# A change to a kernel

A Trainium2 kernel in raw Bass. Each change is traced through the code before it is run; then its result is given, and at the end why.

## The inputs

From the reference program:

~~~python
D_MODEL = 1024
BATCH = 1
SEQ = 256
DEPTH = 4
N_MIXERS = 3
BLOCK = 128
ROPE_THETA = 10000.0
NORM_EPS = 1e-6
A_HEADS = 8
A_HEAD_DIM = D_MODEL // (2 * A_HEADS)
A_V_DIM = 2 * A_HEAD_DIM
A_IN = 4 * A_HEADS * A_HEAD_DIM + A_HEADS * A_V_DIM
B_HEADS = 16
B_HEAD_DIM = D_MODEL // B_HEADS
B_IN = 3 * B_HEADS * B_HEAD_DIM
C_HEADS = 16
C_KV_HEADS = 2
C_GROUP = C_HEADS // C_KV_HEADS
C_HEAD_DIM = 64
WINDOW = 128
C_IN = (C_HEADS + 2 * C_KV_HEADS) * C_HEAD_DIM
ROPE_DIM = 64
FFN_HIDDEN = -(-8 * D_MODEL // (3 * 256)) * 256
N_A = (DEPTH + 2) // 3
N_B = (DEPTH + 1) // 3
N_C = DEPTH // 3
DEPTH_2 = 1
PLE_DIM = 256
HEAD_DIM = 64
ATTN_WIDTH = D_MODEL // 2
ATTN_HEADS = ATTN_WIDTH // HEAD_DIM
SSM_WIDTH = D_MODEL - ATTN_WIDTH
SSM_GROUP = 16
SSM_GROUPS = SSM_WIDTH // SSM_GROUP
SSM_STATE = 64
MIX_WIDTH = ATTN_WIDTH + SSM_WIDTH
IN_WIDTH = 4 * ATTN_WIDTH + 2 * SSM_WIDTH
DILATED_CONFIGS = ((128, 1), (512, 4), (2048, 16))
BLOCK_Q = 128
EPS = 1e-6
DT_MIN = 1e-3
def setup_inputs(seed=0):
    out = dict(first_inputs(seed))
    for name, value in second_inputs(seed + 1).items():
        if name != "x":
            out[name + "_2"] = value
    return out
def setup_inputs(seed=0):
    import zlib
    import numpy as np
    out = dict(_drawn_inputs(seed))
    spreads = {}
    factors = {'c_sinks': 3.933,
     'mix_norm_2': 8.0,
     'q_norm_2': 8.0,
     'k_norm_2': 8.0,
     'lambda_re_2': 64.0,
     'lambda_im_2': 64.0,
     'log_dt_2': 64.0,
     'b_re_2': 64.0,
     'b_im_2': 64.0,
     'c_re_2': 64.0,
     'c_im_2': 64.0,
     'w_glu_2': 4.431,
     'b_glu_2': 64.0,
     'ple_norm_2': 64.0,
     'p_2': 2.914,
     'w_ple_gate_2': 4.347,
     'w_ple_proj_2': 2.92}
    for name, (base, spread) in spreads.items():
        noise = np.random.default_rng([zlib.crc32(name.encode()), seed]).standard_normal(out[name].shape)
        drawn = base * np.exp(spread * noise) if base else spread * noise
        out[name] = __import__('jax').numpy.asarray(drawn.astype(out[name].dtype))
    for name, factor in factors.items():
        out[name] = (out[name] * factor).astype(out[name].dtype)
    return out
~~~

## The kernel

This version passes the check below. Parts that the changes do not touch are left out, as marked.

~~~python
import math
from contextlib import ExitStack
import numpy as np
import concourse.bass as bass
from concourse import mybir
F32 = mybir.dt.float32
F32R = mybir.dt.float32r
I32 = mybir.dt.int32
ALU = mybir.AluOpType
ACT = mybir.ActivationFunctionType
AX = mybir.AxisListType.X
P = 128
TOK = 256
M = TOK // P
D = 1024
KT = D // P
HALF = 32
HD = 64
# ... lines 19 to 21 left out
RING = 3
# ... lines 23 to 34 left out
CONSTS = {}
def constants():
# ... lines 37 to 45 left out
    parts = [
        ("ident", np.eye(P)),
# ... lines 48 to 52 left out
        ("window", np.concatenate([np.where(j > i, 0.0, NEG), causal, causal], 1)),
        ("dilated", np.concatenate([share, share[:, P:]], 1)),
    ]
    at = 0
    for name, a in parts:
        CONSTS[name] = (at, at + a.shape[1])
        at += a.shape[1]
    return np.ascontiguousarray(np.concatenate([a for _, a in parts], 1).astype(np.float32))
constants()
N_CONST = CONSTS["window"][0]
MAP = 384
MASKS = ("window", "dilated")
MIXER = {
# ... lines 66 to 68 left out
    "window": dict(cols=1280, chunks=[("v", "rope_kv"), ("v", "rope"), ("v", "rope"), ("v", "rope"), ("v", "rope")], pairs=8),
}
MIXER["dilated"] = dict(cols=3072, pairs=4)
LAYERS = ["diff", "stick", "window", "diff"]
# ... lines 73 to 75 left out
D_SLOT = {3: (0,), 4: (1, 2), 5: (3,), 6: (4,), 7: (5,), 8: (6, 7)}
D_TURNED = (2, 2, 4, 4, 7, 7, 8, 8)
D_SIDE = (2, 7)
# ... lines 79 to 90 stand in the diff
        n = min(512, cols - c)
        kt = UNIT // n
        out.append([(c, n, k, kt) for k in range(0, KT, kt)])
    return out
def in_chunks(kind):
    if kind == "window":
# ... lines 97 to 104 left out
def weight_units():
    out = []
    for li, kind in enumerate(LAYERS):
# ... lines 108 to 119 left out
def build(nc, a, out, layers=DEPTH):
    ctx = ExitStack()
    with ctx:
        def sb(name, shape, dt=F32):
            return ctx.enter_context(nc.sbuf_tensor(name, shape, dt))
        def sem(name):
            return ctx.enter_context(nc.semaphore(name))
# ... lines 127 to 130 left out
        tok = sb("tok", [P, M, D])
        xt_head = sb("xt_head", [P, KT, TOK], F32R)
# ... lines 133 to 140 left out
        qkv = sb("qkv", [P, M, 3072])
# ... lines 142 to 144 left out
        pr = sb("pr", [P, 2, 768])
# ... lines 146 to 178 left out
        rcp = sb("rcp", [P, 4, 4])
# ... lines 180 to 228 left out
        ps = ctx.enter_context(nc.psum_tensor("ps", [P, 8, 512], F32))
        masks_raw = flat(sc[:, :, :], len(MASKS) * MAP)
        def C(name):
            lo, hi = CONSTS[name]
# ... lines 233 to 245 left out
        unit_used = sem("unit_used")
        evac_v = sem("evac_v")
# ... lines 248 to 251 left out
        turn_used = sem("turn_used")
# ... lines 253 to 263 left out
        xt_ready = sem("xt_ready")
        xt_head_done = sem("xt_head_done")
        xt_rest_done = sem("xt_rest_done")
# ... lines 267 to 280 left out
        m_done = sem("m_done")
        e_done = sem("e_done")
        w_done = sem("w_done")
# ... lines 284 to 289 stand in the diff
        z_cut = sem("z_cut")
        z_log = sem("z_log")
        sp_raw = sem("sp_raw")
# ... lines 293 to 330 left out
        layer_names = LAYERS[:layers]
        inst = [LAYERS[:i].count(k) for i, k in enumerate(LAYERS)]
        w_in = {"diff": a["a_w_in"], "stick": a["b_w_in"], "window": a["c_w_in"]}
        w_out = {"diff": a["a_w_out"], "stick": a["b_w_out"], "window": a["c_w_out"]}
        OUT_UNITS = sum(len(c) for c in col_units(D))
        FFN_UNITS = 3 * NCH
        TOTAL = sum(units_of(k) + OUT_UNITS + FFN_UNITS for k in layer_names) + units_of("dilated") + 1 + OUT_UNITS + 1 + OUT_UNITS
        w_in2, w_out2, w_gate2, w_proj2, w_glu2 = (a[k][0] for k in ("w_in_2", "w_out_2", "w_ple_gate_2", "w_ple_proj_2", "w_glu_2"))
        ADDS = 2 * len(layer_names)
        WEIGHTS = weight_units()
        assert len(WEIGHTS) == TOTAL
        FIRST_RAW = TOTAL - 2 * OUT_UNITS - 2 + PROJ - L_UNITS
# ... lines 343 to 349 stand in the diff
            return t_[:, 4 * (g % 2):4 * (g % 2) + 4, P * (g // 2):P * (g // 2) + P] if by_half else t_[:, 2 * g:2 * g + 2, :]
        def out_unit(c, m):
            return 2 * c + m
# ... lines 353 to 356 left out
        TURNS = sum({"diff": 8, "stick": 8, "window": 5}[k] for k in layer_names) + 9
        GLU_AT = ((4, 0), (5, 0), (7, 0), (7, TOK))
        def glu_bank(j):
            bank, at = GLU_AT[j]
            return ps[:, bank, at:at + TOK]
# ... lines 362 to 366 left out
        def raw(u):
            return qkv[:, 0, 0:UNIT] if u == FIRST_GATE else w_raw[:, u % RING, :]
        def pieces(u):
            row, k0, kt = WEIGHTS[u]
            if row is None:
                return [(slice(1024 * h, 1024 * h + 1024), None, 2) for h in range(2)]
            n = UNIT // kt
            return [(slice(n * t, n * t + n), gain_t[:, k0 + t, row:row + 1], 1 if n == 512 else t % 2) for t in range(kt)]
        def acc_bank(kind, m, c):
            return {"diff": 2 + 2 * m + c, "stick": 2 + m + 2 * c, "window": C_ACC[m, c]}[kind]
# ... lines 377 to 393 left out
        def diff_o(t):
            bank, at = (t // 2, 256 * (t % 2)) if t < 4 else ((0, 256 * (t % 2)) if t < 6 else (1, 0) if t == 6 else (6, 0))
            return ps[:, bank, at:at + 256]
        def diff_xt(g):
            return ps[:, D_XT[g], :].rearrange("p (t c) -> p t c", t=2)
# ... lines 399 to 406 stand in the diff
            return (p_t if t % 4 < 2 else sc)[:, t % 2, :]
        def win_unit(s, m):
            return ps[:, (0, 1, 7, 0, 1)[s], 256 * m:256 * m + 256]
# ... lines 410 to 417 left out
        def cols_of(c):
            return slice(512 * c, 512 * c + 512)
        def heads2(run):
            return run.rearrange("p (c k) -> p c k", c=2)
        spent = [heads2(pr[:, b_, :]) for b_ in range(2)]
        stick_w = [heads2(run) for run in (p_t[:, 0, :], p_t[:, 1, :], sc[:, 0, :], sc[:, 1, :], mix.rearrange("p a b -> p (a b)"))]
        def diagonal(run):
            return run.rearrange("p c (k w) -> p c k w", w=P)[:, :, 0:3:2, :]
        def d_seg(q, c):
            return d_pr[:, 256 * c:256 * c + 256] if q == 1 else d_pr[:, 512 + P * c:512 + P * c + P]
        def seg(t, b, q, c):
            return t[:, b, 256 * c:256 * c + 256] if q == 1 else t[:, b, 512 + P * c:512 + P * c + P]
        @block.sync
        def _(sp):
# ... lines 432 to 435 left out
            def load(u, more, dst1, src1, dst2, src2):
                if u == FIRST_GATE:
                    sp.wait_ge(tok_ready, TOK_PARTS)
                elif u == FIRST_GATE + RING:
                    sp.wait_ge(unit_used, FIRST_GATE - RING + 1)
                elif u >= RING and raw_unit(u - RING):
                    sp.wait_ge(unit_used, u - RING + 1)
                elif u >= RING:
# ... lines 444 to 500 left out
        def _(pool):
# ... lines 502 to 536 left out
            def post_gain(i):
                pool.dma_start(gain[:, :], g[i // 2, 1 + 2 * (i % 2):2 + 2 * (i % 2), :].to_broadcast([P, D])).then_inc(gain_in, 16)
            def s5_loads():
                pool.memset(qkv[:, 0, 1536:2560], 0.0).then_inc(wide_zero, 1)
# ... lines 541 to 558 left out
            pool.dma_start(log_dt, a["log_dt_2"].to_broadcast([P, 2 * TILES])).then_inc(s5_in, 16)
            pool.wait_ge(ident_in, 16)
            pool.wait_ge(masks_in, 16)
            pool.tensor_copy(ident_r[:, :], C("ident"))
# ... lines 563 to 591 left out
            def rope_adds(before):
                for j in (2, 3):
                    for m in range(M):
                        w = cols_of(D_ORDER[j])
                        pool.wait_ge(rope_made, before + M * j + m + 1)
                        pool.tensor_tensor(qkv[:, m, w], qkv[:, m, w], scr_v[:, m, :], ALU.add).then_inc(rope_added, 1)
# ... lines 598 to 615 left out
        def _(act):
# ... lines 617 to 626 left out
            def head(u, more=0, between=None, some=(0, 4)):
                if isinstance(more, int) and more == 0 and u >= TOTAL:
                    return
                s = u % RING
                assert not raw_unit(u)
                if u == FIRST_GATE:
                    act.wait_ge(gate_raw_in, 32)
                else:
                    act.wait_ge(raw_in[s], 32 * (u // RING + (0 if u == FIRST_GATE + RING else 1)) + more * 32)
                if u == FIRST_GATE:
                    act.wait_ge(unit_used, u - 3 * RING + 1)
                elif u >= RING:
                    act.wait_ge(unit_used, u - RING + 1 + more * RING)
                for i, (w, by, count) in enumerate(quarters_of(u, some)[0]):
                    if between and i == 1:
                        between()
                    ins = act.activation(w_head[:, s, w], raw(u)[:, w], ACT.Copy, scale=1.0 if by is None else by)
                    if count:
                        ins.then_inc(head_done, count)
            def entry(by_half, split=None, norm=True, groups=range(4), there=None):
                for g in groups:
                    n["xt"] += 1
                    act.wait_ge(xt_ready, n["xt"])
# ... lines 650 to 655 left out
            def gate_turned(i):
                m, c = GATE_TURNS[i]
                n["xt"] += 1
                act.wait_ge(xt_ready, n["xt"])
# ... lines 660 to 672 left out
            def s5_step_sizes():
                act.wait_ge(s5_in, 16)
                for half in range(2):
                    h_ = slice(64 * half, 64 * half + 64)
# ... lines 677 to 683 left out
                act.activation(V(8), V(6), ACT.Sin).then_inc(s5_a, 1)
            def exps_of(banks, b):
                return [act.activation(seg(pr, b, q, c), banks[:, c, 0:TOK] if q else banks[:, c, TOK:MAP], ACT.Exp, scale=HD ** -0.5,
# ... lines 687 to 692 stand in the diff
                    act.activation(win_turned(i), ps[:, 6, :].rearrange("p (t c) -> p t c", t=2), ACT.Copy).then_inc(turn_used, 1)
# ... lines 694 to 700 stand in the diff
                def exp(t):
                    act.wait_ge(m_done, n["pair"] + t + 1)
                    exps_of(win_s(t), t % 2)
                    act.activation(sink_e[:, t % 2, :], sink_m[:, t % 2, :], ACT.Exp).then_inc(e_done, 1)
                def xt(g):
                    n["xt"] += 1
                    act.wait_ge(xt_ready, n["xt"])
                    act.activation(group(xt_head, g, False), win_xt(g), ACT.Copy).then_inc(xt_head_done, 1)
# ... lines 709 to 718 left out
                head(u + 3 + RING)
                exp(2)
                turned(3)
# ... lines 722 to 732 stand in the diff
                head(u + 5 + RING)
                exp(6)
                spread_out(6)
                exp(7)
                xt(2)
                spread_out(7)
                head(u + 6 + RING, some=(0, 3))
# ... lines 740 to 746 stand in the diff
                squares_of(these[0:2])
                if kind == "ffn":
                    head(u - 2 + RING, some=(0, 2))
# ... lines 750 to 774 left out
            def diff(u, first):
                def chunk_out(j):
                    act.wait_ge(unit_used, u + 2 * j + 2)
                    act.wait_ge(rstd_done, n["rstd"])
                    for m in range(M):
                        last = act.activation(qkv[:, m, cols_of(D_ORDER[j])], ps[:, 2 * (j % 2) + m, :], ACT.Copy, scale=rstd_x[:, m:m + 1])
                    last.then_inc(evac_a, 1)
                def turned(i):
                    n["turn"] += 1
                    act.wait_ge(turn_ready, n["turn"])
                    act.activation(diff_turned(i), ps[:, diff_turn_bank(i), :].rearrange("p (t c) -> p t c", t=2), ACT.Copy).then_inc(turn_used, 1)
                def spread_out(t):
                    act.wait_ge(t_ready, n["pair"] + t + 1)
                    act.activation(spread(t), ps[:, 5, 0:384], ACT.Copy).then_inc(t_done, 1)
                def exp(t):
# ... lines 790 to 796 left out
                    last.then_inc(e_done, 1)
                def head_squares(t):
                    act.wait_ge(o_ready, n["o"] + (t | 1 if t < 6 else t) + 1)
# ... lines 800 to 803 left out
                def xt(g):
                    n["xt"] += 1
                    act.wait_ge(xt_ready, n["xt"])
                    act.activation(group(xt_head, g, False), diff_xt(g), ACT.Copy).then_inc(xt_head_done, 1)
# ... lines 808 to 840 left out
            def stick(u):
                xt_before = n["xt"]
                def chunk_out(j):
                    act.wait_ge(unit_used, u + 2 * j + 2)
                    act.wait_ge(rstd_done, n["rstd"])
                    for m in range(M):
                        last = act.activation(qkv[:, m, cols_of(D_ORDER[j])], ps[:, 2 * (j % 2) + m, :], ACT.Copy, scale=rstd_x[:, m:m + 1])
                    last.then_inc(evac_a, 1)
                def turned(i):
                    n["turn"] += 1
                    act.wait_ge(turn_ready, n["turn"])
                    act.activation(diff_turned(i), ps[:, B_BANK[i], :].rearrange("p (t c) -> p t c", t=2), ACT.Copy).then_inc(turn_used, 1)
                def soft_plus(t):
                    run = spent[t % 2]
                    act.wait_ge(z_cut, t + 1)
                    n["chain"] += 1
                    act.activation(run, run, ACT.Exp).then_inc(a_step, 1)
                    act.wait_ge(a_step, n["chain"])
                    act.activation(run, run, ACT.Ln, bias=1.0).then_inc(z_log, 1)
                def weights(t):
                    act.wait_ge(suf_ready, t + 1)
                    if t >= 5:
                        act.wait_ge(xt_ready, xt_before + (t - 5) // 2 + 1)
                    act.activation(stick_w[t % 5], z_map(t), ACT.Exp).then_inc(stick_e, 1)
                def xt(g):
                    n["xt"] += 1
                    act.wait_ge(xt_ready, n["xt"])
                    act.activation(group(xt_head, g, False), stick_xt(g), ACT.Copy).then_inc(xt_head_done, 1)
# ... lines 869 to 936 left out
            def dilated(u):
# ... lines 938 to 941 left out
                def turned(dst, bank, by=1.0):
                    n["turn"] += 1
                    act.wait_ge(turn_ready, n["turn"])
                    act.activation(dst, ps[:, bank, :].rearrange("p (t c) -> p t c", t=2), ACT.Copy, scale=by).then_inc(turn_used, 1)
                def squares(i):
                    act.wait_ge(in_out, 2 * i + 4)
                    for m in range(M):
                        for h in range(8):
                            at = 16 * i + 8 * m + h
# ... lines 951 to 953 left out
                def exp(t):
# ... lines 955 to 963 left out
                    last.then_inc(e_done, 1)
                def spread_out(t):
                    act.wait_ge(t_ready, n["pair"] + t + 1)
                    if t:
                        act.wait_ge(o_ready, n["o"] + t)
                    for c in range(2):
                        last = act.activation(d_spread[c], ps[:, 2 + c, 0:MAP], ACT.Copy)
                    last.then_inc(t_done, 1)
# ... lines 972 to 1088 left out
            for j, m, lo, hi, ready in LAST_PARTS:
                act.wait_ge(*((bank_ready, n["bank"] + ready) if ready < 3 else (unit_used, u + ready - 1)))
                act.activation(qkv[:, m, 512 * j + lo:512 * j + hi], ps[:, 2 * j + m + lo // 256, 0:hi - lo], ACT.Sigmoid, scale=rstd_x[:, m:m + 1]).then_inc(evac_a, 1)
            assert u + 4 == TOTAL
        @block.vector
        def _(dve):
# ... lines 1095 to 1099 left out
            def rest(u, more=0, some=(0, 4)):
                if isinstance(more, int) and more == 0 and u >= TOTAL:
                    return
                s = u % RING
                these, there = quarters_of(u, some)
                for w, by, count in these:
                    there += count
                    dve.wait_ge(head_done, quarters(u) + there + (0 if count else 1) + more * 4 * RING)
                    hd = w_head[:, s, w].bitcast(F32)
                    if by is None:
                        ins = dve.tensor_tensor(w_rest[:, s, w], w_raw[:, s, w], hd, ALU.subtract)
                    else:
                        ins = dve.scalar_tensor_tensor(w_rest[:, s, w], raw(u)[:, w], by, hd, ALU.mult, ALU.subtract)
                    if count:
                        ins.then_inc(rest_done, count)
            def xt_rest_of(g, by_half):
                n["xt"] += 1
                dve.wait_ge(xt_head_done, n["xt"])
                dve.tensor_tensor(group(xt_rest, g, by_half), group_bank(g, by_half), group(xt_head, g, by_half).bitcast(F32),
                                  ALU.subtract).then_inc(xt_rest_done, 1)
            def gate_rest(i):
# ... lines 1121 to 1123 left out
                dve.tensor_tensor(group(xt_rest, 2 * m + c, True), group_bank(i, True), group(xt_head, 2 * m + c, True).bitcast(F32),
                                  ALU.subtract).then_inc(xt_rest_done, 1)
# ... lines 1126 to 1158 left out
            def entered(m, c):
                w = cols_of(c)
                dve.scalar_tensor_tensor(x[:, m, w], tok[:, m, w], rstd_post[:, m:m + 1], x[:, m, w], ALU.mult, ALU.add).then_inc(x_ready, 1)
            def residual(kind, u, before_window=False):
                these, banks = closing(kind, u)
                at = {p_[0:2]: n["sq"] + 1 + i for i, p_ in enumerate(these)}
# ... lines 1165 to 1212 left out
            def rope(dst, src, m, heads, added_elsewhere=None):
# ... lines 1214 to 1216 left out
                by = rstd_x[:, m:m + 1]
# ... lines 1218 to 1287 left out
            def dilated(u):
# ... lines 1289 to 1319 left out
                def qk_norm():
                    dve.wait_ge(qk_sq, 2)
                    rsqrt(qk_sum, 32, HD, qk_rows[1:])
                    for i in range(2):
                        for m in range(M):
                            v = tok[:, m, 512 * i:512 * i + 512].rearrange("p (h d) -> p h d", d=HD)
                            by = qk_rstd[:, 16 * i + 8 * m:16 * i + 8 * m + 8].unsqueeze(2).to_broadcast([P, 8, HD])
# ... lines 1327 to 1334 left out
                def gated(t):
                    dve.wait_ge(e_done, n["pair"] + t + 1)
                    step(dve.reciprocal(rcp[:, t % 4, :], den[:, t % 2, :]))
                    dve.wait_ge(o_ready, n["o"] + t + 1)
                    divided(t, ps[:, 7, 0:256])
                    dve.wait_ge(o_done_v, O_V + t + 1)
                    w = slice(P * t, P * t + P)
                    dve.tensor_tensor(tok[:, :, w], tok[:, :, w], ga_d[:, :, w], ALU.mult).then_inc(tok_ready, 1)
# ... lines 1343 to 1345 left out
                def ssm_part(k):
                    dve.wait_ge(yg_done, k + 1)
                    if k % 2 == 0:
                        dve.wait_ge(turn_used, TURNS - 1 + k // 2)
# ... lines 1350 to 1425 left out
            def divided(t, o):
                r = rcp[:, t % 4, :]
                dve.tensor_tensor(tok[:, :, P * t:P * t + P].rearrange("p m (c d) -> p m c d", c=2),
                                  o.rearrange("p (m c d) -> p m c d", m=M, c=2),
                                  r.rearrange("p (m c) -> p m c", m=M).unsqueeze(3).to_broadcast([P, M, 2, HD]), ALU.mult).then_inc(o_done_v, 1)
            def window(u):
                def chunk_out(s):
                    dve.wait_ge(unit_used, u + s + 1)
                    for m in range(M):
                        src = win_unit(s, m)
                        if s:
                            d = qkv[:, m, 256 * s - 256:256 * s].rearrange("p (h d) -> p h d", d=HD)
                            last = rope([d], src.rearrange("p (h d) -> p h d", d=HD), m, 4)
                        else:
                            k2 = qkv[:, m, 1280:1536].rearrange("p (h r d) -> p h r d", h=2, r=2)
                            dve.tensor_scalar(qkv[:, m, 1152:1280], src[:, 128:256], rstd_x[:, m:m + 1], None, ALU.mult)
                            last = rope([k2[:, :, 0, :], k2[:, :, 1, :]], src[:, 0:128].rearrange("p (h d) -> p h d", d=HD), m, 2)
                    last.then_inc(evac_v, 1)
                def peak(t):
                    b, scale = t % 2, HD ** -0.5
                    v = lambda a_: a_[:, b, :].rearrange("p (q c) -> p q c", q=2)
                    sk = sinks[:, 2 * t:2 * t + 2].unsqueeze(1).to_broadcast([P, 2, 2])
                    dve.wait_ge(s_ready, n["pair"] + t + 1)
                    dve.tensor_reduce(mx[:, b, 2:4], win_s(t)[:, :, 0:TOK], AX, ALU.max)
                    step(dve.tensor_reduce(mx[:, b, 0:2], win_s(t)[:, :, TOK:MAP], AX, ALU.max))
                    step(dve.scalar_tensor_tensor(v(mx), v(mx), scale, sk, ALU.mult, ALU.max))
                    dve.tensor_tensor(v(sink_m), sk, v(mx), ALU.subtract)
                    dve.tensor_scalar(neg_m[:, b, :], mx[:, b, :], -1.0, None, ALU.mult).then_inc(m_done, 1)
                def sums(t):
                    dve.wait_ge(e_done, n["pair"] + t + 1)
# ... lines 1456 to 1465 stand in the diff
                    dve.tensor_tensor(group(xt_rest, g, False), win_xt(g), group(xt_head, g, False).bitcast(F32), ALU.subtract)\
                       .then_inc(xt_rest_done, 1)
                chunk_out(0)
                chunk_out(1)
                rest(u + 0 + RING)
                chunk_out(2)
# ... lines 1472 to 1509 stand in the diff
                def chunk_out(j):
                    dve.wait_ge(unit_used, u + 2 * j + 2)
                    w = cols_of(D_ORDER[j])
                    for m in range(M):
                        if n["rope"] >= M:
                            dve.wait_ge(rope_added, n["rope"] - M + 1)
                        rope([qkv[:, m, w].rearrange("p (h d) -> p h d", d=HD)],
                             ps[:, 2 * (j % 2) + m, :].rearrange("p (h d) -> p h d", d=HD), m, 8, rope_made)
                        n["rope"] += 1
                        if j < 2:
                            dve.wait_ge(rope_made, n["rope"])
                            dve.tensor_tensor(qkv[:, m, w], qkv[:, m, w], scr_v[:, m, :], ALU.add).then_inc(rope_added, 1)
                def peak(t):
# ... lines 1523 to 1525 left out
                    step(dve.tensor_reduce(mx[:, b, 0:2], ps[:, 6:8, TOK:MAP], AX, ALU.max))
                    dve.tensor_scalar(neg_m[:, b, :], mx[:, b, :], -HD ** -0.5, None, ALU.mult).then_inc(m_done, 1)
                def mixed(t):
                    b = t % 2
                    dve.wait_ge(e_done, n["pair"] + t + 1)
                    step(dve.reciprocal(rcp[:, b, :], den[:, b, :]))
                    if t == 0:
                        dve.wait_ge(lam_there, 1)
                    step(dve.tensor_scalar(rcp_l[:, b, :], rcp[:, b, :], lam_neg[:, inst[li]:inst[li] + 1], None, ALU.mult))
                    w = [mix[:, b, 256:384], mix[:, b, 0:256]]
                    for q in range(M):
                        last = dve.tensor_scalar(w[q], seg(pr, b, q, 0), rcp[:, b, 2 * q:2 * q + 1], None, ALU.mult)
                    step(last)
                    for q in range(M):
                        last = dve.scalar_tensor_tensor(w[q], seg(pr, b, q, 1), rcp_l[:, b, 2 * q + 1:2 * q + 2], w[q], ALU.mult, ALU.add)
                    last.then_inc(w_done, 1)
                def heads_norm(some):
                    lo, hi = some
                    dve.wait_ge(o_done_a, o_before + hi)
                    i = 2 * (lo % 4)
                    rsqrt(sq_o[:, lo // 4, i:i + 2 * (hi - lo)], 2 * (hi - lo), P)
                    for t in range(lo, hi):
                        for m in range(M):
                            at = 2 * (t - lo) + m
# ... lines 1550 to 1552 left out
                def xt(g):
                    n["xt"] += 1
                    dve.wait_ge(xt_head_done, n["xt"])
                    dve.tensor_tensor(group(xt_rest, g, False), diff_xt(g), group(xt_head, g, False).bitcast(F32), ALU.subtract)\
                       .then_inc(xt_rest_done, 1)
# ... lines 1558 to 1586 left out
            def stick(u):
                def chunk_out(j):
                    dve.wait_ge(unit_used, u + 2 * j + 2)
                    for m in range(M):
                        last = dve.tensor_scalar(qkv[:, m, cols_of(D_ORDER[j])], ps[:, 2 * (j % 2) + m, :], rstd_x[:, m:m + 1],
                                                 HD ** -0.5 if j < 4 else 1.0, ALU.mult, ALU.mult)
                    last.then_inc(evac_v, 1)
# ... lines 1594 to 1599 left out
                def xt(g):
                    n["xt"] += 1
                    dve.wait_ge(xt_head_done, n["xt"])
                    dve.tensor_tensor(group(xt_rest, g, False), stick_xt(g), group(xt_head, g, False).bitcast(F32), ALU.subtract)\
                       .then_inc(xt_rest_done, 1)
# ... lines 1605 to 1718 left out
            for i, (c, m, lo, hi, _) in enumerate(LAST_PARTS):
# ... lines 1720 to 1723 left out
                dve.tensor_tensor(x[:, m, w], x[:, m, w], qkv[:, m, w], ALU.add).then_inc(x_out, 1)
        @block.tensor
        def _(pe):
            n = dict(xt=0, turn=0, ev_a=0, ev_v=0, rope=0, tok=0, x=0, o_a=0, o_v=0, pair=0, o=0, ffn=0)
            ident = C("ident")
# ... lines 1729 to 1745 left out
            def turn_x(g):
                pe.wait_ge(*entering["x"][g])
                pe.wait_ge(xt_rest_done, n["xt"] - 1)
# ... lines 1749 to 1751 left out
                last.then_inc(xt_ready, 1)
# ... lines 1753 to 1757 left out
            def late_entry(u, half_ready=None):
                base = entering["base"]
                def heads(g):
# ... lines 1761 to 1771 left out
                def x_rests(g, last=False):
                    half, m = g % 2, g // 2
                    pe.wait_ge(xt_rest_done, base + g + 1)
# ... lines 1775 to 1793 left out
            def narrow_entry(u, posts):
# ... lines 1795 to 1803 left out
                def heads(g):
# ... lines 1805 to 1808 left out
                def x_rests(g, last=False):
                    pe.wait_ge(xt_rest_done, base + g + 1)
# ... lines 1811 to 1828 left out
            def closing_products(kind, u, xt, second, after_turns):
# ... lines 1830 to 1835 left out
                for c in range(2):
                    for k in (6, 7):
                        by_w_rest(bank(0, c), XT, k, 0, (u + c) % RING, 512 * (k % 4), 512)
                    pe.wait_ge(xt_rest_done, xt + 4)
# ... lines 1840 to 1850 left out
            def entry(u, waits, by_half, second=1, between=lambda: None):
                def transposes(g):
                    pe.wait_ge(*waits[g])
                    if n["xt"] >= 2:
                        pe.wait_ge(xt_rest_done, n["xt"] - 1)
# ... lines 1856 to 1861 left out
                    last.then_inc(xt_ready, 1)
                    n["xt"] += 1
                def products(g):
                    half = g % 2 if by_half else g // 2
                    unit = u + second * half
                    pe.wait_ge(xt_rest_done, base + g + 1)
# ... lines 1868 to 1908 left out
            def late_rows_turned():
# ... lines 1910 to 1913 left out
                pe.transpose(ps[:, 5, KT * R:KT * R + PAR], s5_rows, ident[0:PAR, 0:PAR]).then_inc(late_turned, 1)
# ... lines 1915 to 1922 left out
            def dilated(u):
                tr, pair, tok_ = (n[k] for k in ("turn", "pair", "tok"))
# ... lines 1925 to 1972 left out
                def weights_turned(t):
                    pe.wait_ge(e_done, pair + t + 1)
# ... lines 1975 to 1978 left out
                def values(t):
                    pe.wait_ge(t_done, pair + t + 1)
                    for c in range(2):
                        col = P * t + HD * c
                        v0, v1 = (v_d[:, m, col:col + HD] for m in range(M))
# ... lines 1984 to 1987 left out
                    last.then_inc(o_ready, 1)
# ... lines 1989 to 2013 left out
                def glu(k):
                    raw_there(u + GLU)
                    pe.wait_ge(yg_done, k + 1)
                    for j in range(4):
                        last = pe.matmul(glu_bank(j), raw_w(u + GLU, 512 * k + P * j, P), yg[:, k, :], start=k == 0 and j < 3, stop=k == 3,
                                         skip_group_check=True)
# ... lines 2020 to 2053 left out
                pe.wait_ge(turn_used, tr + 2)
# ... lines 2055 to 2063 left out
                pe.wait_ge(turn_used, tr + 3)
# ... lines 2065 to 2079 left out
                pe.wait_ge(turn_used, tr + 5)
# ... lines 2081 to 2086 left out
                pe.wait_ge(turn_used, tr + 6)
# ... lines 2088 to 2091 left out
                pe.wait_ge(t_done, pair + 1)
                scores(1)
                pe.wait_ge(in_out, 8)
                pe.wait_ge(turn_used, tr + 7)
# ... lines 2096 to 2101 left out
                pe.wait_ge(o_done_v, n["o_v"] + 1)
# ... lines 2103 to 2105 left out
                pe.wait_ge(turn_used, tr + 8)
# ... lines 2107 to 2110 left out
                pe.wait_ge(o_done_v, n["o_v"] + 2)
# ... lines 2112 to 2114 left out
                pe.wait_ge(turn_used, tr + 9)
                o_turn(0)
                readout(5)
                pe.wait_ge(t_done, pair + 3)
# ... lines 2119 to 2126 left out
                pe.wait_ge(o_done_v, n["o_v"] + 3)
# ... lines 2128 to 2146 left out
                def turned(i):
                    m, c = GATE_TURNS[i]
                    pe.wait_ge(*there[i])
                    if i >= 2:
                        pe.wait_ge(xt_rest_done, base + i - 1)
                    for t in range(4):
                        last = pe.transpose(ps[:, 6 + i % 2, P * t:P * t + P], x[:, m, P * (4 * c + t):P * (4 * c + t) + P], ident)
                    last.then_inc(xt_ready, 1)
                    n["xt"] += 1
                def gate_products(i):
# ... lines 2157 to 2165 left out
                    pe.wait_ge(xt_rest_done, base + i + 1)
# ... lines 2167 to 2182 left out
            def diff(u):
                tr, pair, xt, tok_, rope_, ev_a = (n[k] for k in ("turn", "pair", "xt", "tok", "rope", "ev_a"))
# ... lines 2185 to 2196 left out
                def turn_group(i):
# ... lines 2198 to 2201 left out
                    if i == 7:
                        pe.wait_ge(t_done, pair + 3)
                    elif i not in D_SIDE and i:
                        pe.wait_ge(turn_used, tr + i)
# ... lines 2206 to 2210 left out
                def scores(t):
# ... lines 2212 to 2214 left out
                    else:
                        pe.wait_ge(e_done, pair + t)
                    pe.wait_ge(turn_used, tr + D_TURNED[t])
# ... lines 2218 to 2225 left out
                def weights_turned(t):
                    if t == 0:
                        pe.wait_ge(turn_used, tr + 3)
                    elif t == 3:
                        pe.wait_ge(turn_used, tr + 8)
                    if t:
                        pe.wait_ge(t_done, pair + t)
# ... lines 2233 to 2236 left out
                def values(t):
                    pe.wait_ge(t_done, pair + t + 1)
# ... lines 2239 to 2241 left out
                    col = 2048 + P * t
                    v0, v1 = qkv[:, 0, col:col + P], qkv[:, 1, col:col + P]
                    o = [diff_o(t)[:, P * q:P * q + P] for q in range(M)]
                    blk = [spread(t)[:, P * i:P * i + P] for i in range(3)]
                    pe.matmul(o[1], blk[0], v0, start=True, stop=False)
                    pe.matmul(o[1], blk[1], v1, start=False, stop=True)
                    pe.matmul(o[0], blk[2], v0, start=True, stop=True).then_inc(o_ready, 1)
                def tok_turned(g):
                    if g == 0:
                        pe.wait_ge(t_done, pair + 7)
                    elif g == 2:
                        pe.wait_ge(e_done, pair + 8)
                    pe.wait_ge(tok_ready, tok_ + (1, 1, 2, 3)[g])
                    for t in range(2):
                        for m in range(M):
                            k = 2 * g + t
                            last = pe.transpose(ps[:, D_XT[g], TOK * t + P * m:TOK * t + P * m + P], tok[:, m, P * k:P * k + P], ident)
                    last.then_inc(xt_ready, 1)
# ... lines 2260 to 2275 left out
                for t in range(4, 7):
                    if t == 4:
                        tok_turned(1)
                        tok_turned(0)
# ... lines 2280 to 2282 left out
                pe.wait_ge(xt_rest_done, xt + 2)
# ... lines 2284 to 2291 left out
                tok_turned(2)
# ... lines 2293 to 2297 left out
                pe.wait_ge(xt_rest_done, xt + 3)
                out_products(u + 14, 0, 4, 0)
                tok_turned(3)
                pe.wait_ge(rest_done, 4 * (u + 16))
                out_products(u + 15, 1, 4, 0)
                n["xt"] += 4
                closing_products("diff", u + 14, xt, (4, 4), 2)
                for k, by in (("turn", 8), ("pair", 8), ("tok", 3), ("rope", 8), ("ev_a", 2), ("o", 8), ("o_a", 8)):
# ... lines 2306 to 2312 stand in the diff
                    if s >= 3 and m == 0:
                        pe.wait_ge(evac_v, ev_v + s - 2)
                    for k in range(KT):
# ... lines 2316 to 2318 left out
                            between()
                        last = product(win_unit(s, m), XT, k, m, (u + s) % RING, 256 * k, 256, k == 0, k == KT - 1)
                    if m:
# ... lines 2322 to 2330 stand in the diff
                            c = 1280 + P * t if i == 0 else 256 * (i - 1) + P * t
                            last = pe.transpose(ps[:, 6, TOK * t + P * m:TOK * t + P * m + P], qkv[:, m, c:c + P], ident)
                    last.then_inc(turn_ready, 1)
                def scores(t):
                    if t == 0:
                        pe.wait_ge(wt_done, 4)
                    pe.wait_ge(turn_used, tr + t // 2 + 2)
                    if t >= 2:
                        pe.wait_ge(t_done, pair + t - 1)
                    half = [slice(HD * c, HD * c + HD) for c in range(2)]
                    for c in range(2):
                        pe.matmul(win_s(t)[:, c, 0:MAP], ident_r[:, :], mask, start=True, stop=False, skip_group_check=True)
                    for c, r in enumerate(half):
                        pe.matmul(win_s(t)[:, c, 0:TOK], q_t[r, t, P:2 * P], k_t[r, t // 4, :], start=False, stop=True, skip_group_check=True)
                    for c, r in enumerate(half):
# ... lines 2346 to 2383 stand in the diff
                    out_tile(unit_, c, k, m)
                    return out_tile(unit_, c, k + 1, m)
                half_unit(1, 0)
                half_unit(1, 1)
                def two_weights_turned(t):
                    weights_turned(t)
                    weights_turned(t + 1)
                for s in range(2, 5):
# ... lines 2392 to 2399 stand in the diff
                    if s >= 3:
                        values(2 * s - 6)
                        values(2 * s - 5)
                turn_group(4)
# ... lines 2404 to 2410 stand in the diff
                out_products(u + 5, 0, 2, 1).then_inc(unit_used, 1)
                weights_turned(4)
                weights_turned(5)
# ... lines 2414 to 2419 left out
                values(4)
                values(5)
                pe.wait_ge(t_done, pair + 7)
# ... lines 2423 to 2429 stand in the diff
                pe.wait_ge(xt_rest_done, xt + 3)
                out_products(u + 7, 0, 4, 0)
                out_tile(u + 7, 0, 4, 1)
# ... lines 2433 to 2443 stand in the diff
                tr, xt, ev_v, ev_a = (n[k] for k in ("turn", "xt", "ev_v", "ev_a"))
                out_of = [(evac_v, ev_v + 1), (evac_a, ev_a + 1), (evac_v, ev_v + 2), (evac_a, ev_a + 2), (evac_a, ev_a + 3), (evac_v, ev_v + 3)]
                def unit(s):
                    j, half = s // 2, s % 2
                    if j >= 2 and not half:
                        pe.wait_ge(*out_of[j - 2])
                        pe.wait_ge(turn_used, tr + {2: 1, 3: 4, 4: 6, 5: 8}[j])
# ... lines 2451 to 2456 left out
                def turn_group(i):
                    what, first = D_GROUPS[i]
                    pe.wait_ge(*out_of[D_CHUNK[i]])
                    if i == 3:
                        pe.wait_ge(turn_used, tr + 2)
                    for t in range(2):
                        for m in range(M):
                            c = (1024 if what == "k" else 0) + P * (first + t)
                            last = pe.transpose(ps[:, B_BANK[i], TOK * t + P * m:TOK * t + P * m + P], qkv[:, m, c:c + P], ident)
                    last.then_inc(turn_ready, 1)
                def maps(t):
                    pe.wait_ge(turn_used, tr + D_TURNED[t])
                    if t >= 2:
                        pe.wait_ge(stick_e, t - 1)
                    half = [slice(HD * c, HD * c + HD) for c in range(2)]
                    for c, r in enumerate(half):
                        pe.matmul(z_map(t)[:, c, 0:256], k_t[r, t, 0:P], q_t[r, t, :], start=True, stop=True, skip_group_check=True)
                    for c, r in enumerate(half):
                        last = pe.matmul(z_map(t)[:, c, 256:384], k_t[r, t, P:2 * P], q_t[r, t, P:2 * P], start=False, stop=True,
                                         skip_group_check=True)
                    last.then_inc(z_ready, 1)
                def suffixes(t):
                    pe.wait_ge(sp_done, t + 1)
                    for c in range(2):
                        z, run = z_map(t)[:, c, :], spent[t % 2][:, c, :]
# ... lines 2482 to 2485 left out
                def values(t):
                    pe.wait_ge(stick_done, t + 1)
                    pe.wait_ge(*out_of[4 + t // 4])
                    if t >= 4:
                        pe.wait_ge(xt_rest_done, xt + t // 2 - 1)
                    heads = [slice(HD * c, HD * c + HD) for c in range(2)]
# ... lines 2492 to 2496 left out
                    if t % 2:
                        last.then_inc(xt_ready, 1)
# ... lines 2499 to 2516 left out
                for m in range(M):
                    for k in (0, 2):
                        if m == 0:
                            pe.wait_ge(xt_rest_done, xt + k // 2 + 1)
# ... lines 2521 to 2535 left out
                pe.wait_ge(xt_rest_done, xt + 3)
# ... lines 2537 to 2660 left out
~~~

## The check

Each version is built for the chip and then run in the instruction-level simulator with its race detector on. The run must end, and the outputs must be finite and agree with the reference within bounds. A version can fail by a data race, a semaphore race, a deadlock, NaN or inf, wrong values, a read of memory that it has not written, or a refusal by the build. The simulator fills memory that was never written with NaN and refuses most reads of bytes that still belong to an earlier tile.

## Change 1, to the kernel above

~~~diff
--- before.py
+++ after.py
@@ -79,12 +79,12 @@
 D_XT = (5, 4, 7, 6)
 B_BANK = (0, 2, 3, 2, 0, 1, 2, 3)
 B_XT = (0, 1, 0, 1)
-C_XT = (6, 7, 6, 4)
+C_XT = (7, 0, 6, 3)
 L_ORDER = (4, 0, 1, 2, 3, 5)
 L_UNITS = 12
 PROJ, OUT_A, GLU, OUT_S = L_UNITS, L_UNITS + 1, L_UNITS + 3, L_UNITS + 4
 RAW_UNITS = 4
-C_ACC = {(0, 0): 0, (0, 1): 7, (1, 0): 1, (1, 1): 2}
+C_ACC = {(0, 0): 7, (0, 1): 0, (1, 0): 1, (1, 1): 2}
 def col_units(cols):
     out = []
     for c in range(0, cols, 512):
@@ -284,6 +284,7 @@
         t_ready = sem("t_ready")
         t_done = sem("t_done")
         o_ready = sem("o_ready")
+        shares_there = sem("shares_there")
         o_done_a = sem("o_done_a")
         o_done_v = sem("o_done_v")
         z_ready = sem("z_ready")
@@ -343,7 +344,7 @@
         FIRST_GATE = TOTAL - OUT_UNITS
         TOK_PARTS = 3 * layer_names.count("diff") + 4
         EV_A = sum(c[0] == "a" for k in layer_names for c in MIXER[k]["chunks"])
-        O_V = 8 * layer_names.count("window")
+        O_V = 0
         def kmaj(w):
             return w.rearrange("(t p) n -> p t n", p=P)
         def group(t_, g, by_half):
@@ -399,8 +400,7 @@
         def win_xt(g):
             return ps[:, C_XT[g], :].rearrange("p (t c) -> p t c", t=2)
         def win_o(t):
-            at = 256 * (t % 2)
-            return ps[:, (7, 7, 6, 3)[t // 2], at:at + 256]
+            return ps[:, C_XT[t // 2], TOK * (t % 2):TOK * (t % 2) + TOK]
         def win_s(t):
             return ps[:, 2 + 2 * (t % 2):4 + 2 * (t % 2), :]
         def win_p(t):
@@ -687,6 +687,7 @@
                                        bias=neg_m[:, b, 2 * q + c:2 * q + c + 1], accum_out=den[:, b, 2 * q + c:2 * q + c + 1])
                         for q in range(M) for c in range(2)]
             def window(u):
+                xt_before = n["xt"]
                 def turned(i):
                     n["turn"] += 1
                     act.wait_ge(turn_ready, n["turn"])
@@ -694,7 +695,7 @@
                 def spread_out(t):
                     act.wait_ge(t_ready, n["pair"] + t + 1)
                     if t >= 4:
-                        act.wait_ge(o_ready, n["o"] + t - 3)
+                        act.wait_ge(xt_ready, xt_before + (t - 4) // 2 + 1)
                     for c in range(2):
                         last = act.activation(win_p(t)[:, 384 * c:384 * c + 384], win_s(t)[:, c, 0:384], ACT.Copy)
                     last.then_inc(t_done, 1)
@@ -722,11 +723,12 @@
                 exp(3)
                 spread_out(2)
                 spread_out(3)
+                act.wait_ge(unit_used, u + 5)
                 xt(0)
-                head(u + 4 + RING)
                 exp(4)
                 turned(4)
                 xt(1)
+                head(u + 4 + RING)
                 exp(5)
                 spread_out(4)
                 spread_out(5)
@@ -740,7 +742,6 @@
                 xt(3)
                 head(u + 6 + RING, some=(3, 4))
                 n["pair"] += 8
-                n["o"] += 8
                 return close("window", u + 9)
             def close(kind, u, before_window=False):
                 these, banks = closing(kind, u)
@@ -1456,10 +1457,11 @@
                     step(dve.tensor_tensor(den2[:, t % 2, :], den[:, t % 2, :], sink_e[:, t % 2, :], ALU.add))
                     dve.reciprocal(rcp[:, t % 4, :], den2[:, t % 2, :]).then_inc(w_done, 1)
                     dve.wait_ge(w_done, n["pair"] + t + 1)
-                def heads_out(t):
-                    dve.wait_ge(o_ready, n["o"] + t + 2)
-                    divided(t, win_o(t))
-                    divided(t + 1, win_o(t + 1))
+                    for lo, hi, q in ((512, 768, 0), (0, 512, 1)):
+                        run = pr[:, t % 2, lo:hi].rearrange("p (c k) -> p c k", c=2)
+                        by = rcp[:, t % 4, 2 * q:2 * q + 2].unsqueeze(2).to_broadcast([P, 2, (hi - lo) // 2])
+                        last = dve.tensor_tensor(run, run, by, ALU.mult)
+                    last.then_inc(shares_there, 1)
                 def xt(g):
                     n["xt"] += 1
                     dve.wait_ge(xt_head_done, n["xt"])
@@ -1472,38 +1474,33 @@
                 peak(0)
                 peak(1)
                 rest(u + 1 + RING)
+                sums(0)
+                sums(1)
                 rest(u + 2 + RING)
                 chunk_out(3)
-                sums(0)
-                sums(1)
                 peak(2)
                 peak(3)
-                rest(u + 3 + RING)
-                heads_out(0)
-                chunk_out(4)
                 sums(2)
                 sums(3)
+                rest(u + 3 + RING)
+                chunk_out(4)
                 xt(0)
                 peak(4)
+                xt(1)
                 peak(5)
-                heads_out(2)
-                xt(1)
-                rest(u + 4 + RING)
                 sums(4)
                 sums(5)
+                rest(u + 4 + RING)
                 peak(6)
                 peak(7)
+                sums(6)
+                sums(7)
                 rest(u + 5 + RING)
-                heads_out(4)
-                sums(6)
                 xt(2)
-                sums(7)
                 rest(u + 6 + RING, some=(0, 3))
-                heads_out(6)
                 xt(3)
                 rest(u + 6 + RING, some=(3, 4))
                 n["pair"] += 8
-                n["o"] += 8
                 residual("window", u + 9)
                 return u + 9
             def diff(u, li, o_before):
@@ -2306,7 +2303,7 @@
                     n[k] += by
                 return u + 16
             def window(u):
-                tr, pair, o_, o_v, xt, ev_v = (n[k] for k in ("turn", "pair", "o", "o_v", "xt", "ev_v"))
+                tr, pair, xt, ev_v = (n[k] for k in ("turn", "pair", "xt", "ev_v"))
                 i_ = MAP * MASKS.index("window")
                 mask = masks_r[:, i_:i_ + MAP]
                 def half_unit(s, m, between=None):
@@ -2322,9 +2319,7 @@
                         last.then_inc(unit_used, 1)
                 def turn_group(i):
                     pe.wait_ge(evac_v, ev_v + i + 1)
-                    if i == 4:
-                        pe.wait_ge(xt_rest_done, xt + 1)
-                    elif i:
+                    if i:
                         pe.wait_ge(turn_used, tr + i)
                     for t in range(2):
                         for m in range(M):
@@ -2346,38 +2341,25 @@
                         last = pe.matmul(win_s(t)[:, c, TOK:MAP], q_t[r, t, 0:P], k_t[r, t // 4, 0:P], start=False, stop=True, skip_group_check=True)
                     last.then_inc(s_ready, 1)
                 def weights_turned(t):
-                    pe.wait_ge(e_done, pair + t + 1)
+                    pe.wait_ge(shares_there, t + 1)
                     b = t % 2
                     for c in range(2):
-                        for i, run in enumerate((seg(pr, b, 1, c)[:, 0:P], seg(pr, b, 1, c)[:, P:2 * P], seg(pr, b, 0, c))):
+                        for i, run in enumerate((seg(pr, b, 0, c), seg(pr, b, 1, c)[:, 0:P], seg(pr, b, 1, c)[:, P:2 * P])):
                             last = pe.transpose(win_s(t)[:, c, P * i:P * i + P], run, ident)
                     last.then_inc(t_ready, 1)
                 def values(t):
                     pe.wait_ge(t_done, pair + t + 1)
-                    if t == 2:
-                        pe.wait_ge(o_done_v, o_v + 2)
-                    elif t == 4:
+                    if t == 4:
                         pe.wait_ge(turn_used, tr + 5)
-                    for c in range(2):
-                        col = 1152 + HD * (t // 4)
-                        v0, v1 = qkv[:, 0, col:col + HD], qkv[:, 1, col:col + HD]
-                        o = [win_o(t)[:, P * q + HD * c:P * q + HD * c + HD] for q in range(M)]
-                        blk = [win_p(t)[:, 384 * c + P * i:384 * c + P * i + P] for i in range(3)]
-                        pe.matmul(o[1], blk[0], v0, start=True, stop=False)
-                        pe.matmul(o[1], blk[1], v1, start=False, stop=True)
-                        last = pe.matmul(o[0], blk[2], v0, start=True, stop=True)
-                    last.then_inc(o_ready, 1)
-                def tok_turned(g):
-                    pe.wait_ge(o_done_v, o_v + 2 * g + 2)
-                    if g == 0:
-                        pe.wait_ge(turn_used, tr + 4)
-                    elif g == 3:
-                        pe.wait_ge(t_done, pair + 8)
-                    for t in range(2):
-                        for m in range(M):
-                            k = 2 * g + t
-                            last = pe.transpose(ps[:, C_XT[g], TOK * t + P * m:TOK * t + P * m + P], tok[:, m, P * k:P * k + P], ident)
-                    last.then_inc(xt_ready, 1)
+                    col = 1152 + HD * (t // 4)
+                    v0, v1 = qkv[:, 0, col:col + HD], qkv[:, 1, col:col + HD]
+                    heads = [slice(HD * c, HD * c + HD) for c in range(2)]
+                    for c, r in enumerate(heads):
+                        pe.matmul(win_o(t)[r, :], v0, win_p(t)[:, MAP * c:MAP * c + TOK], start=True, stop=False, skip_group_check=True)
+                    for c, r in enumerate(heads):
+                        last = pe.matmul(win_o(t)[r, P:TOK], v1, win_p(t)[:, MAP * c + TOK:MAP * c + MAP], start=False, stop=True, skip_group_check=True)
+                    if t % 2:
+                        last.then_inc(xt_ready, 1)
                 def out_tile(unit_, c, t, m):
                     return product(ps[:, acc_bank("window", m, c), :], XT, t, m, unit_ % RING, 512 * (t % 4), 512, t == 0, t == KT - 1)
                 def out_products(unit_, c, k, m):
@@ -2392,8 +2374,6 @@
                     half_unit(s, 0)
                     turn_group(0 if s == 2 else s - 1)
                     half_unit(s, 1, (lambda: turn_group(1)) if s == 2 else (lambda: two_weights_turned(2 * s - 6)))
-                    if s == 4:
-                        tok_turned(0)
                     if s >= 2:
                         scores(2 * s - 4)
                         scores(2 * s - 3)
@@ -2404,7 +2384,6 @@
                 pe.wait_ge(rest_done, 4 * (u + 6))
                 pe.wait_ge(evac_v, ev_v + 5)
                 out_products(u + 5, 0, 0, 0)
-                tok_turned(1)
                 out_products(u + 5, 0, 0, 1)
                 pe.wait_ge(xt_rest_done, xt + 2)
                 out_products(u + 5, 0, 2, 0)
@@ -2423,7 +2402,6 @@
                 for k in (0, 2):
                     last = out_products(u + 6, 1, k, 1)
                 last.then_inc(unit_used, 1)
-                tok_turned(2)
                 weights_turned(7)
                 values(6)
                 pe.wait_ge(rest_done, 4 * (u + 8))
@@ -2433,11 +2411,10 @@
                 values(7)
                 pe.wait_ge(rest_done, 4 * (u + 9))
                 out_products(u + 8, 1, 4, 0)
-                tok_turned(3)
                 out_tile(u + 8, 1, 4, 1)
                 n["xt"] += 4
                 closing_products("window", u + 7, xt, (5, 5), 0)
-                for k, by in (("turn", 5), ("pair", 8), ("o", 8), ("o_v", 8), ("ev_v", 5)):
+                for k, by in (("turn", 5), ("pair", 8), ("ev_v", 5)):
                     n[k] += by
                 return u + 9
             def stick(u):
~~~

### Trace

1. The diff, in order.
- C_XT becomes (7, 0, 6, 3); C_ACC puts (m0, c0) in bank 7 and (m0, c1) in bank 0.
- Semaphore `shares_there` is added; O_V becomes 0.
- `win_o(t)` now is half of bank C_XT[t // 2], the same bank as `win_xt`.
- ACT: `xt_before`; `spread_out(t>=4)` waits on `xt_ready`; `unit_used >= u + 5` goes before `xt(0)`; `head(u + 4 + RING)` moves after `xt(1)`; n["o"] advance removed.
- DVE: `sums` scales `pr` in place; `heads_out` removed; the sequence is reordered.
- PE: the `xt_rest_done` wait leaves `turn_group(4)`; `weights_turned` waits `shares_there` and reorders its blocks; `values` writes transposed outputs and increments `xt_ready`; `tok_turned` and its waits are gone; o and o_v advances removed.

2. Is the scaling of `pr` correct? `seg` puts q=1 at 256*c, thus 0:512, and q=0 at 512 + 128*c, thus 512:768. The two runs are (512, 768, q=0) and (0, 512, q=1), giving [P, 2, 128] and [P, 2, 256]. `den` uses column 2q+c, and `rcp[..., 2*q:2*q+2]` supplies c=0,1. The reciprocal is waited for through `w_done >= pair + t + 1`. Shapes and values match, and both DVE operands are legal SBUF reads.

3. Can `exp(t+2)` overwrite `pr[t%2]` too soon? It waits `m_done` of peak(t+2), which waits scores(t+2), which waits `t_done >= pair + t + 1`; that spread follows the transposes of t. For t=0 this is t_done pair+1, after weights_turned(0). There is one window layer, so the absolute `shares_there >= t + 1` also fits: 1 through 8. The `den` buffer is closed by sums(t) preceding peak(t+2) on DVE.

4. Is the transposed product right? Blocks are now (k0,q0), (k0,q1), (k1,q1). `v0` as stationary [128, 64] times the first 256 columns gives [64, 256]; `v1` times columns 256:384 adds to columns 128:256. Partitions 0:64 and 64:128 are separate quadrant pairs, so each start clears only the bits on its own head's partitions. The odd t uses columns 256:512 after the even t's group closed. The bank holds features by tokens for tiles 2g and 2g+1, exactly what `xt(g)` copies.

5. Are the output banks free at `values`?
- t=0,1, bank 7: it held unit 2; `turn_group(2)` at s=3 waits `evac_v >= ev_v + 3`, so it is free.
- t=2,3, bank 0: it held unit 3; `turn_group(3)` at s=4 waits ev_v+4.
- t=4,5, bank 6: `turn_used >= tr + 5` protects it.
- t=6,7, bank 3: `t_done >= pair + 7` means the map of t=6 has been read.

6. Is `win_p` reused safely? spread_out(4) and (5) overwrite slots 0 and 1 and wait xt_ready xt_before+1, which values(1) raises. spread_out(6) and (7) wait +2, raised by values(3). These waits do the work of the removed o_ready waits.

7. Does ACT `xt(0)` overwrite the projection's XT? It writes `xt_head` tiles 0 and 1, still read by half_unit(4, 1). The new `unit_used >= u + 5` covers all five input units. DVE's `xt(0)` follows `xt_head_done`. The moved head is for unit u+7, and nothing in values(3) needs it, so no cycle appears. That side holds.

8. What orders PE's first output product after `xt(0)`? Formerly `turn_group(4)` had `pe.wait_ge(xt_rest_done, xt + 1)`. Now it waits `evac_v >= ev_v + 5` and `turn_used >= tr + 4`. The lines then are `rest_done >= 4 * (u + 6)`, `evac_v >= ev_v + 5`, `out_products(u + 5, 0, 0, 0)`, `out_products(u + 5, 0, 0, 1)`, and only afterwards `xt_rest_done >= xt + 2`.

9. Each remaining wait, tested in turn. `turn_used` tr+4 comes from ACT turned(3), before spread_out(2), spread_out(3) and xt(0). `rest_done` for unit u+5 comes from DVE rest(u + 2 + RING), well before xt(0). `evac_v` ev_v+5 comes from DVE chunk_out(4), immediately before xt(0) on DVE. scores(5) waits t_done pair+4, from spread_out(3), still before ACT's xt(0). values(3) waits the same value. None implies either half of xt(0) has finished or started.

10. The accesses that collide: `out_products(u + 5, 0, 0, 0)` does tiles k=0,1 for m=0, reading XT tiles 0 and 1, while ACT writes `group(xt_head, 0, False)` and DVE writes `group(xt_rest, 0, False)`. It also writes bank acc_bank(0, 0) = 7 with start at t == 0, while ACT and DVE read `win_xt(0)` = bank 7. The Trainium skill's PSUM page states that a TensorE write meeting a ScalarE or VectorE access in the same bank and quadrant is a collision error, and software must guard by bank. The next call, m=1, has the same unordered XT read. The body of `product` is left out; its printed calls pass no group count, and other callers put the xt waits outside it.

11. The rest, briefly. Bank 0 as accumulator for c=1 comes after xt_rest_done xt+2, so it is free. Bank 1 is free after ev_v+5, and bank 2 after t_done pair+7. The o and o_v counts are dropped on ACT, DVE and PE together, and O_V = 0 matches the absence of window increments on `o_done_v`.

12. Weighing: the transposed values and scaling are consistent, but removal of the xt+1 wait leaves SBUF and bank 7 accesses unordered on every schedule. Stale XT would also give finite wrong values, but the race detector should report the unordered pair first. The forecast is a data race in the window layer.

Verdict before the run: it fails with a data race (chance of passing: 5 in 100).

### Result

The version failed with a data race.

~~~text
RaceCondition: Single-core race (core 0)
READ(xt_head) without proper synchronization with prior op WRITE(xt_head) which is Activation instruction #649, but this READ is only synchronized with Activation instructions through #648.
Prior Instruction I-1945 : ACT Activation wait:S[xt_ready]>=29 out=[dt.float32r@xt_head_set:[[2048, 128], [1, 512]]] in=[dt.float32@ps_set+3584:[[4096, 128], [1, 512]], 0, 1, 0] func=ActivationFunctionType.Copy  update:S[xt_head_done]++1
Current Instruction I-8639 :  PE Matmult wait:S[evac_v]>=8 out=[dt.float32@ps_set+3584:[[4096, 128], [1, 512]]] in=[dt.float32r@w_head_set+2048:[[6144, 128], [1, 512]], dt.float32r@xt_head_set:[[2048, 128], [1, 128]]] start_tensor_calc=True stop_tensor_calc=False tile_size=(128, 128) tile_position=(0, 0) 
~~~

## Trying a fix

Steps 8 to 10 found it: PE #I-8639, waiting only evac_v >= 8, reads xt_head and writes bank 7 unordered after I-1945, ACT's xt(0). A repair can supply the removed wait xt_rest_done >= xt + 1 before the first output product.

~~~diff
--- before.py
+++ after.py
@@ -2384,4 +2384,5 @@
                 pe.wait_ge(rest_done, 4 * (u + 6))
                 pe.wait_ge(evac_v, ev_v + 5)
+                pe.wait_ge(xt_rest_done, xt + 1)
                 out_products(u + 5, 0, 0, 0)
                 out_products(u + 5, 0, 0, 1)
~~~

DVE's xt(0) follows ACT's through xt_head_done, so the wait orders both XT writes and both bank 7 reads before both products. Its producers need only unit_used u + 5, values(1) and earlier weights, all issued before it on PE; exp(4) and turned(4) come after, so no cycle appears. The remaining risk is a second fault in left-out lines, such as the next layer's banks after the C_ACC swap; passing is likely. Chance of passing: 85 in 100.

The patched version passed the check.

The run confirms that the fault is gone in the simulator; the patched version was not run on a chip. The patch cures it and gives up only the unsafe overlap. Back in `turn_group(4)` the wait would also hold its bank 6 transposes.

`evac_v >= 8` is the one wait that the message prints on I-8639; PE passes other waits before it, among them `rest_done >= 4 * (u + 6)`, and by step 9 none of them covers `xt(0)`. The forecast's "need only" is false: DVE reaches `xt(0)` after `rest(u + 3 + RING)`, whose head waits on `raw_in`.

## Why change 1 failed

A read of XT tiles, and a start in a bank that holds their source, must be ordered after both copies of `xt(0)`. The code decides this. Before the change the `xt_rest_done` wait in `turn_group(4)` supplied it, through DVE's own wait on `xt_head_done`.

A chip is exposed too, since its engines are independent and stale XT can be read. The Trainium skill's PSUM page makes a TensorE write meeting a ScalarE or VectorE read in one bank and quadrant a hardware error.

The trace in hindsight. The forecast before the first run was right. Steps 8 to 10 decided it: the removed `xt_rest_done` wait, the bound of each remaining wait, and the read of XT tiles 0 and 1 with a start in bank 7. The body of `product` is left out, as step 10 said; the message confirms the unguarded read for the first product. It does not report the bank 7 accesses as a race. The patched version orders them as well, because its wait covers both `xt(0)` reads. Its pass agrees with the closures of steps 2 to 7 and 11 in the simulator.

To carry over. When a stage such as `tok_turned` is removed and a wait inside a neighbouring helper goes with it, list what that wait protected and what the new layout needs from it, here both the operand tiles and the PSUM bank. Then check that each later reader and writer still has a wait reaching past the last copy.
